# Adaptive-norm transformer with differential attention, convolution mixing and latent attention layers

A Trainium2 kernel in Tile, and a series of changes to it. Each change is traced through the code, then its result is given.

The kernel runs attention, convolution, pooling and feed-forward layers on 128-token tiles, with `dense` and `out_proj` as generators over weight pieces. `piece` loads weights by a chained sync-queue DMA into `raw` and splits them with ScalarE and VectorE into a high and a low part in `hl`. In `dense` and `out_proj`, TensorE accumulates three products of those parts in `acc` banks, while most transposes and small products use `aux` banks. Transposes and normalizations that can wait are appended to `self.later` as closures and traced later by `pop` and `flush`. Tile derives the waits from the traced order of reads and writes, so a read waits only for writers traced before it.

## The inputs

The reference program's inputs, by name, type and shape:

~~~text
x: float32 [1, 256, 1024]
c: float32 [1, 1024]
ctx: float32 [1, 256, 1024]
c_ctx: float32 [1024]
w_mod: float32 [2, 1024, 6144]
b_mod: float32 [2, 6144]
norm1_g: float32 [2, 1024]
w_in: float32 [2, 1024, 2304]
q_norm_g: float32 [2, 64]
k_norm_g: float32 [2, 64]
lambda_q1: float32 [2, 64]
lambda_k1: float32 [2, 64]
lambda_q2: float32 [2, 64]
lambda_k2: float32 [2, 64]
subln_g: float32 [2, 128]
pool_w: float32 [2, 4, 64, 64]
pool_scale: float32 [2, 256]
conv_dw_w: float32 [2, 31, 256]
conv_dw_b: float32 [2, 256]
conv_ln_g: float32 [2, 256]
conv_ln_b: float32 [2, 256]
w_out: float32 [2, 1024, 1024]
norm2_g: float32 [2, 1024]
w_ffn_in: float32 [2, 1024, 5632]
w_ffn_out: float32 [2, 2816, 1024]
positions_2: int32 [1, 256]
rel_bias_2: float32 [32, 8]
attn_norm_2: float32 [2, 1024]
w_in_2: float32 [2, 1024, 2208]
g_cq_2: float32 [2, 384]
g_ckv_2: float32 [2, 256]
w_uq_2: float32 [2, 384, 768]
w_ukv_2: float32 [2, 256, 1024]
g_mla_q_2: float32 [2, 96]
g_mla_k_2: float32 [2, 96]
g_dil_q_2: float32 [2, 64]
g_dil_k_2: float32 [2, 64]
w_out_2: float32 [2, 1024, 1024]
ffn_norm_2: float32 [2, 1024]
w_up_2: float32 [2, 1024, 5632]
conv_w_2: float32 [2, 3, 5632]
conv_b_2: float32 [2, 5632]
w_down_2: float32 [2, 2816, 1024]
~~~

## The kernel

This version passes the check below. Parts that the changes do not touch are left out, as marked.

~~~python
import math
from contextlib import ExitStack, nullcontext
import numpy as np
import concourse.bass as bass
import concourse.tile as tile
from concourse import mybir
F32 = mybir.dt.float32
F32R = mybir.dt.float32r
BF16 = mybir.dt.bfloat16
I32 = mybir.dt.int32
AF = mybir.ActivationFunctionType
ALU = mybir.AluOpType
AX = mybir.AxisListType
PSUM = mybir.MemoryType.PSUM if hasattr(mybir, "MemoryType") else bass.MemoryType.PSUM
DRAM = bass.MemoryType.DRAM
P = 128
D = 1024
KD = D // P
SEQ = 256
DEPTH = 2
GRID_W = 64
H1, HD = 4, 64
FF = 2816
NF = FF // P
EPS = 1e-6
CONV_K = 31
CPAD = CONV_K // 2
MH, MQK, MNOPE, MROPE = 8, 96, 64, 32
QL, KVL = 384, 256
DH = 8
THETA = 10000.0
MAGIC = float(0x5F3759DF)
RND = float(1.5 * 2 ** 23)
NEG = -1.0e30
LAG = 2
TAPS = 1.4
C_ID, C_COS, C_SIN, C_INVF, C_SELC, C_SELB, NCONST = 0, 128, 256, 384, 400, 402, 402 + 256
def _bucket(rel):
    nb, n = 16, np.abs(rel)
    max_exact = nb // 2
    large = max_exact + (
        np.log(np.maximum(n, 1).astype(np.float32) / np.float32(max_exact)) / np.float32(math.log(1024 / max_exact))
        * np.float32(nb - max_exact)
    ).astype(np.int32)
    large = np.minimum(large, nb - 1)
    return (rel > 0).astype(np.int32) * nb + np.where(n < max_exact, n, large)
def _constants():
    k = np.zeros((P, NCONST), np.float32)
    k[:, C_ID:C_ID + P] = np.eye(P, dtype=np.float32)
    t = np.arange(SEQ)
    half = HD // 2
    inv = np.float32(THETA) ** (-np.arange(0, half, 2, dtype=np.float32) / np.float32(half))
    ang = np.concatenate(
        [(t // GRID_W).astype(np.float32)[:, None] * inv, (t % GRID_W).astype(np.float32)[:, None] * inv], axis=-1)
    cos, sin = np.cos(ang).astype(np.float32), np.sin(ang).astype(np.float32)
    ci = np.repeat(cos, 2, axis=1)
    si = np.stack([-sin, sin], axis=-1).reshape(SEQ, HD)
    for tt in range(2):
        k[:, C_COS + tt * HD:C_COS + (tt + 1) * HD] = ci[tt * P:(tt + 1) * P]
        k[:, C_SIN + tt * HD:C_SIN + (tt + 1) * HD] = si[tt * P:(tt + 1) * P]
    mh = MROPE // 2
    k[:, C_INVF:C_INVF + mh] = np.float32(THETA) ** (-np.arange(mh, dtype=np.float32) / np.float32(mh))
    for s in range(2):
        for r in (s, s + 2):
            k[r, C_SELC + s] = 1.0
            k[r, C_SELB + s * P:C_SELB + (s + 1) * P] = 1.0
    band = np.zeros((SEQ, 4, SEQ), np.float32)
    for g, w in enumerate((2, 4, 8, 16)):
# ... lines 69 to 77 left out
    one[32] = np.where(cnt > 0, np.log(np.maximum(cnt, 1)), NEG)
    return {"k_main": k, "k_band": band.reshape(2, P, 4 * SEQ), "k_one": one}
class _Space:
    pass
class _Kernel:
    def __init__(self, ctx, tc, io, out):
# ... lines 84 to 87 left out
        pool = lambda name, bufs, **kw: ctx.enter_context(tc.tile_pool(name=name, bufs=bufs, **kw))
# ... lines 89 to 104 left out
    def nm(self, s):
        self.n += 1
        return f"{s}{self.n}"
    def A8(self, shape, dt=F32):
        return self.big.tile(shape, dt, tag="A8", name=self.nm("a8_"))
    def S4(self, shape, dt=F32):
        return self.s4.tile(shape, dt, tag="S4", name=self.nm("s4_"))
    def S2(self, shape, dt=F32):
        return self.s2.tile(shape, dt, tag="S2", name=self.nm("s2_"))
    def sm(self, n, dt=F32):
        assert n <= 32
        t = self.small.tile([P, 32], dt, tag="sm", name=self.nm("sm_"))
        return t[:, :n]
    def bank(self, pool="aux"):
        return getattr(self, pool).tile([P, 512], F32, tag=pool, name=self.nm(f"{pool}_"))
    def dma(self, dst, src):
        last = self.last
        with self.tc.issue_after(last) if last is not None else nullcontext():
            i = self.nc.sync.dma_start(dst, src)
        self.last = getattr(i, "ins", i)
    def mm(self, o, lhsT, rhs, start=True, stop=True):
        self.nc.tensor.matmul(o, lhsT, rhs, start=start, stop=stop)
    def rstd(self, ss, n, inv_d):
        g = self.nc.gpsimd
        v, y = self.sm(n), self.sm(n)
        g.tensor_scalar(v, ss, float(inv_d), EPS, op0=ALU.mult, op1=ALU.add)
        g.tensor_tensor(y, v, self.mhalf[:, :n], op=ALU.pow)
        return y
# ... lines 133 to 144 left out
    def pop(self, n=1):
        for _ in range(min(n, len(self.later))):
            self.later.pop(0)()
    def flush(self):
        self.pop(len(self.later))
    def load(self, view, a, b):
        n = a * b
        raw = self.wraw.tile([P, 1024], F32, tag="raw", name=self.nm("raw_"))
        self.dma(raw[:, :n].rearrange("p (a b) -> p a b", a=a), view)
        return raw
    def piece(self, view, a, b):
        nc = self.nc
        n = a * b
        raw = self.load(view, a, b)
        hl = self.whl.tile([P, 2, 1024], F32R, tag="hl", name=self.nm("hl_"))
        nc.scalar.copy(hl[:, 0, :n], raw[:, :n])
        nc.vector.tensor_sub(hl[:, 1, :n], raw[:, :n], hl[:, 0, :n].bitcast(F32))
        hi = hl[:, 0, :n].rearrange("p (a b) -> p a b", a=a)
        lo = hl[:, 1, :n].rearrange("p (a b) -> p a b", a=a)
        return hi, lo
    def wview(self, w, k0, nk, c0, c1):
        return w[k0 * P:(k0 + nk) * P, c0:c1].rearrange("(k p) c -> p k c", p=P)
    def dense(self, stat, nk, w, c0, c1, toks, evac, splits=None, kpp=None, early=False):
        n = c1 - c0
        splits = splits or [(0, n)]
        kpp = kpp or max(1, 1024 // n)
        banks = {(t, j): self.bank("acc") for t in toks for j in range(len(splits))}
        for k0 in range(0, nk, kpp):
            kn = min(kpp, nk - k0)
            hi, lo = self.piece(self.wview(w, k0, kn, c0, c1), kn, n)
            for t in toks:
                for kk in range(kn):
                    k = k0 + kk
                    for j, (s0, s1) in enumerate(splits):
                        o = banks[t, j][:, :s1 - s0]
                        self.mm(o, stat(0, k, t), hi[:, kk, s0:s1], start=(k == 0), stop=False)
                        self.mm(o, stat(0, k, t), lo[:, kk, s0:s1], start=False, stop=False)
                        self.mm(o, stat(1, k, t), hi[:, kk, s0:s1], start=False, stop=(k == nk - 1))
                if early and k0 == 0:
                    self.flush()
                if k0 + kn == nk:
                    for j, (s0, s1) in enumerate(splits):
                        evac(t, j, banks[t, j][:, :s1 - s0])
            if k0 + kn < nk:
                self.pop(-(-len(self.later) * kpp // (nk - k0 - kn)))
            yield
    def transpose4(self, srcs, rows=P):
        b = self.bank()
        for j, s in enumerate(srcs):
            self.nc.tensor.transpose(b[:rows, j * P:(j + 1) * P], s, self.ident)
        return b[:rows, :len(srcs) * P].rearrange("p (j t) -> p j t", t=P)
    def setup(self):
        nc, io = self.nc, self.io
        km = self.cst.tile([P, NCONST], F32, tag="km", name="km")
        nc.scalar.dma_start(km, io["k_main"])
        rows = self.S2([16, P])
        self.dma(rows[0:8, :], io["c"].rearrange("o (k p) -> (o k) p", p=P))
        self.dma(rows[8:16, :], io["c_ctx"].rearrange("(k p) -> k p", p=P))
        self.ident = km[:, C_ID:C_ID + P]
        self.cosI = km[:, C_COS:C_COS + P].rearrange("p (t d) -> p t d", t=2)
        self.sinS = km[:, C_SIN:C_SIN + P].rearrange("p (t d) -> p t d", t=2)
        self.invf = km[:, C_INVF:C_INVF + 16]
        self.selc = km[0:4, C_SELC:C_SELC + 2]
        self.selb = [km[0:4, C_SELB + s * P:C_SELB + (s + 1) * P] for s in range(2)]
        self.mean_w = self.cst.tile([P, P], F32, tag="mean_w", name="mean_w")
        nc.gpsimd.memset(self.mean_w, 1.0 / 256.0)
        self.mean_c = self.mean_w[:, 0:1]
        self.ones = self.cst.tile([P, P], F32, tag="ones", name="ones")
        nc.gpsimd.memset(self.ones, 1.0)
        self.mhalf = self.cst.tile([P, 32], F32, tag="mhalf", name="mhalf")
        nc.gpsimd.memset(self.mhalf, -0.5)
        b = self.bank()
        nc.tensor.transpose(b[:, :16], rows, self.ident[:16, :16])
        cc, th, si = self.sm(16), self.sm(16), self.sm(16)
        nc.vector.tensor_copy(cc, b[:, :16])
        nc.scalar.activation(th, cc, AF.Tanh, scale=0.5)
        nc.vector.tensor_scalar(cc, cc, 0.5, None, op0=ALU.mult)
        nc.vector.scalar_tensor_tensor(si, th, 1.0, cc, op0=ALU.add, op1=ALU.mult)
        self.cs = self.cst.tile([P, KD, 4], F32R, tag="cs", name="cs")
        self.csf = self.cst.tile([P, KD, 2], F32, tag="csf", name="csf")
        v = si.rearrange("p (s k) -> p k s", s=2)
        nc.vector.tensor_copy(self.csf, v)
        nc.vector.tensor_copy(self.cs[:, :, 0:2], v)
        nc.vector.tensor_sub(self.cs[:, :, 2:4], v, self.cs[:, :, 0:2].bitcast(F32))
    def columns(self, items, tag):
        nc = self.nc
        n = max(r + ap.shape[0] for r, ap, _ in items)
        rows = self.setp.tile([n, P], F32, tag=f"rows{tag[:3]}", name=self.nm("rows"))
        if any(ap.shape[1] < P for _, ap, _ in items):
            nc.gpsimd.memset(rows, 0.0)
        for r, ap, c in items:
            self.dma(rows[r:r + ap.shape[0], c:c + ap.shape[1]], ap)
        def turn():
            b = self.bank()
            nc.tensor.transpose(b[:, :n], rows, self.ident[:n, :n])
            cols = self.lay.tile([P, n], F32, tag=tag, name=self.nm(tag))
            nc.vector.tensor_copy(cols, b[:, :n])
            return cols
        return turn
    def ada_bias(self, l, part, dst):
        self.dma(dst, self.io["b_mod"][l:l + 1, part * D:(part + 1) * D].partition_broadcast(P))
    def ada_rows_native(self, l, part):
        banks = [self.bank("acc") for _ in range(2)]
# ... lines 248 to 287 left out
    def rows_to_cols(self, dst, bcol):
        rows, sel = self._rows
        for n in range(2):
            b = self.bank()
            for j in range(4):
                self.mm(b[:, 2 * j:2 * j + 2], rows[n][:, j * P:(j + 1) * P], sel)
            self.nc.vector.tensor_tensor(
                dst[:, 4 * n:4 * n + 4, :], b[:, 0:8].rearrange("p (k s) -> p k s", s=2),
                bcol[:, 4 * n:4 * n + 4].unsqueeze(2).to_broadcast([P, 4, 2]), op=ALU.add)
    def sums_to_cols(self, dst, bcol):
        for s, acc in self._accs.items():
            b = self.bank()
            for j in range(KD):
                self.mm(b[:, j:j + 1], acc[:, j * P:(j + 1) * P], self.ones[:, 0:1])
            self.nc.vector.tensor_add(dst[:, :, s], b[:, 0:KD], bcol)
    def rows_to_gates(self, gates):
        rows, _ = self._rows
        for n in range(2):
            for s, g in enumerate(gates):
                b = self.bank()
                self.mm(b, self.selb[s], rows[n])
                self.nc.vector.tensor_add(g[:, n * 512:(n + 1) * 512], g[:, n * 512:(n + 1) * 512], b)
    def sums_to_gates(self, gates):
        for s, acc in self._accs.items():
            for n in range(2):
                b = self.bank()
                self.mm(b, self.ones, acc[:, n * 512:(n + 1) * 512])
                self.nc.vector.tensor_add(
                    gates[s][:, n * 512:(n + 1) * 512], gates[s][:, n * 512:(n + 1) * 512], b)
    def gate(self, l, part, slot):
        g = self.gatep.tile([P, D], F32, tag=f"gate{slot}", name=self.nm("gate"), bufs=1)
        self.ada_bias(l, part, g)
        return g
    def half_square(self, x, h, ss):
        junk = self.junkp.tile([P, 512], BF16, tag="junk", name=self.nm("jk"))
        self.nc.scalar.activation(
            junk, x[:, h * 512:(h + 1) * 512], AF.Square, scale=D ** -0.5, accum_out=ss[:, h:h + 1])
    def mean_square(self, x):
        ss = self.sm(2)
        for h in range(2):
            self.half_square(x, h, ss)
        return self.halves_rstd(ss)
    def halves_rstd(self, ss, y=None):
        g, v, y = self.nc.gpsimd, self.sm(1), self.sm(1) if y is None else y
        g.tensor_scalar(v, ss[:, 0:1], ss[:, 1:2], EPS, op0=ALU.add, op1=ALU.add)
        g.tensor_tensor(y, v, self.mhalf[:, :1], op=ALU.pow)
        return y
    def parts(self, T):
        if T > 256:
            return [self.A8([P, 4, T], F32R) for _ in range(2)]
        t = self.A8([P, 2, 4, T], F32R)
        return [t[:, 0], t[:, 1]]
    def norm_out(self, T):
        if T <= 256:
            ts = [self.A8([P, 2, 4, T], F32R) for _ in range(2)]
            return [[t[:, 0], t[:, 1]] for t in ts]
        return [[self.A8([P, 4, T], F32R) for _ in range(2)] for _ in range(2)]
    def norm_front(self, x):
        xs, r = self.S4([P, D]), self.mean_square(x)
        for h in range(2):
            cs = slice(h * 512, (h + 1) * 512)
            self.nc.vector.tensor_scalar(xs[:, cs], x[:, cs], r, None, op0=ALU.mult)
        return xs
    def norm_back(self, x, t, G, S, out, halves=(0, 1)):
        nc = self.nc
        i = t * P
        for h in halves:
# ... lines 355 to 362 left out
            else:
# ... lines 364 to 372 left out
                nc.vector.tensor_sub(lo, tmp, hi.bitcast(F32))
    def norm_T(self, res, toks, G, S, out, scaled=True):
        for t in toks:
            self.norm_back(self.norm_front(res(t)) if scaled else res(t), t, G, S, out)
    def norm_step(self, res, G, S, out):
        def done(t):
            xs = self.norm_front(res(t))
            self.later.append(lambda: self.norm_back(xs, t, G, S, out))
        return done
# ... lines 382 to 390 left out
        def products(dst, h, hi, lo, c0, c1):
            for j in range(2):
                o = dst[j][:, c0:c1]
                for kk in range(4):
                    wh, wl = hi[:, kk, j * P:(j + 1) * P], lo[:, kk, j * P:(j + 1) * P]
                    self.mm(o, wh, hT[0][h][:, kk, c0:c1], start=(h == 0 and kk == 0), stop=False)
                    self.mm(o, wh, hT[1][h][:, kk, c0:c1], start=False, stop=False)
                    self.mm(o, wl, hT[0][h][:, kk, c0:c1], start=False, stop=(h == 1 and kk == 3))
# ... lines 399 to 443 left out
    def ffn_narrow(self, hT, w1, w2, act, evac, done):
# ... lines 445 to 461 left out
        for fp in range(NF // 2):
            yield from self.ffn_pair(hT, 256, w1, fp, act)
            hids[fp] = self._hid
            if 0 < fp < last:
                second([fp - 1], hids)
                yield
                yield
        second([last - 1, last], hids, True)
        yield
    def ffn_wide(self, hT, w1, w2, act, evac, done):
# ... lines 472 to 487 left out
        for fps in (range(0, 6), range(6, 11)):
            hids, prev = {}, None
            acc = [self.bank("acc") for _ in range(4)]
            for fp in fps:
# ... lines 492 to 496 left out
                prev = fp
            second(acc, [prev], hids, 0, False, True)
            yield
            acc = [self.bank("acc") for _ in range(4)]
            tail = 4 if fps[-1] == 10 else 1
            for fp in fps[:-tail]:
                second(acc, [fp], hids, 1, fp == fps[0], False)
                yield
            second(acc, list(fps[-tail:]), hids, 1, False, True)
            yield
    def setup1(self, l):
        nc, io = self.nc, self.io
        lam_init = 0.8 - 0.6 * math.exp(-0.3 * l)
        rows = lambda ap: ap.rearrange("(k p) -> k p", p=P)
        it, r, at = [], 0, {}
        for name, ap in (
            ("n1", rows(io["norm1_g"][l])), ("n2", rows(io["norm2_g"][l])), ("ps", rows(io["pool_scale"][l])),
            ("db", rows(io["conv_dw_b"][l])), ("lg", rows(io["conv_ln_g"][l])), ("lb", rows(io["conv_ln_b"][l])),
            ("dw", io["conv_dw_w"][l].rearrange("t (c p) -> (t c) p", p=P)), ("sg", io["subln_g"][l:l + 1, :]),
        ):
            it.append((r, ap, 0))
            at[name] = r
            r += ap.shape[0]
        for name in ("q_norm_g", "k_norm_g"):
            at[name] = r
            it.append((r, io[name][l:l + 1, :], 0))
            it.append((r, io[name][l:l + 1, :], HD))
            r += 1
        tcols = self.columns(it, f"c1_{l}")
        tbcol = self.columns([(0, rows(io["b_mod"][l]), 0)], f"cb_{l}")
        lay = lambda shape, tag: self.lay.tile(
            shape, F32, tag=tag if len(shape) == 4 and shape[1] == 2 or tag == "poolw" else f"{tag}{l}", name=f"{tag}{l}")
        gb = self.setp.tile([P, 6, HD], F32, tag="gb", name=self.nm("gb"))
        pw = lay([P, 2, P], "poolw")
        nc.gpsimd.memset(pw, 0.0)
        for j, name in enumerate(("q_norm_g", "k_norm_g", "lambda_q1", "lambda_q2", "lambda_k1", "lambda_k2")):
            self.dma(gb[:, j, :], io[name][l:l + 1, :].partition_broadcast(P))
        for g in range(4):
            o = (g % 2) * HD
            self.dma(pw[o:o + HD, g // 2, o:o + HD], io["pool_w"][l, g])
        S = _Space()
        def rest():
            cols, bcol = tcols(), tbcol()
            sg = lay([P, 1], "sg")
            nc.vector.tensor_scalar(sg, cols[:, at["sg"]:at["sg"] + 1], 1.0 - lam_init, None, op0=ALU.mult)
            ropeA, ropeB = lay([P, 2, 2, HD], "ropeA"), lay([P, 2, 2, HD], "ropeB")
            for j in range(2):
                for tt in range(2):
                    nc.vector.tensor_mul(ropeA[:, j, tt, :], self.cosI[:, tt, :], gb[:, j, :])
                    sv = self.sinS[:, tt, :].rearrange("p (i e) -> p i e", e=2)
                    gv = gb[:, j, :].rearrange("p (i e) -> p i e", e=2)
                    ov = ropeB[:, j, tt, :].rearrange("p (i e) -> p i e", e=2)
                    for e in range(2):
                        nc.vector.tensor_mul(ov[:, :, e], sv[:, :, e], gv[:, :, 1 - e])
            nc.vector.tensor_mul(gb[:, 2:4, :], gb[:, 2:4, :], gb[:, 4:6, :])
            lsum, lexp = self.sm(2), self.sm(2)
            nc.vector.tensor_reduce(lsum, gb[:, 2:4, :], AX.X, ALU.add)
            nc.scalar.activation(lexp, lsum, AF.Exp)
            nlam = lay([P, 1], "nlam")
            nc.vector.tensor_sub(nlam, lexp[:, 1:2], lexp[:, 0:1])
            nc.vector.tensor_scalar(nlam, nlam, -lam_init, None, op0=ALU.add)
            S.cols, S.bcol, S.sg, S.ropeA, S.ropeB, S.nlam = cols, bcol, sg, ropeA, ropeB, nlam
            S.col = lambda name, j=0: cols[:, at[name] + j:at[name] + j + 1]
            S.part = lambda p: bcol[:, p * KD:(p + 1) * KD]
        S.at, S.pw, S.rest = at, pw, rest
        S.mod = lay([P, 4, KD, 2], "mod")
        return S
    def modulation(self, S, l, which, gname):
        lay = lambda tag: self.lay.tile([P, 2, KD], F32, tag=f"{tag}{l}{which}", name=f"{tag}{l}{which}")
        G, Sv = lay("G"), lay("S")
        for s in range(2):
            self.nc.vector.scalar_tensor_tensor(
                G[:, s, :], S.mod[:, 2 * which + 1, :, s], 1.0, S.cols[:, S.at[gname]:S.at[gname] + KD],
                op0=ALU.add, op1=ALU.mult)
            self.nc.vector.tensor_copy(Sv[:, s, :], S.mod[:, 2 * which, :, s])
        return (lambda t: G[:, t // 2, :]), (lambda t: Sv[:, t // 2, :])
    def start(self):
        nc, io = self.nc, self.io
        rows = lambda ap: ap.rearrange("(k p) -> k p", p=P)
        cols = self.columns([(0, rows(io["norm1_g"][0]), 0), (KD, rows(io["b_mod"][0, 0:2 * D]), 0)], "c0_0")()
        nc.vector.tensor_scalar(cols[:, 2 * KD:], cols[:, 2 * KD:], 1.0, None, op0=ALU.add)
        res = [self.A8([P, 2, D]) for _ in range(2)]
        for t in range(4):
            nc.scalar.dma_start(res[t // 2][:, t % 2, :], io[("x", "ctx")[t // 2]][0, t % 2 * P:(t % 2 + 1) * P, :])
        xT = [self.A8([P, 4, 512]) for _ in range(2)]
        hT = self.norm_out(512)
        G = self.lay.tile([P, 2, KD], F32, tag="G00", name="G00")
        Sv = self.lay.tile([P, 2, KD], F32, tag="S00", name="S00")
        ps = self.bank("ob")
        banks = [[self.bank("acc") for _ in range(2)] for _ in range(2)]
        wm = io["w_mod"][0]
        def mod(c):
            rb, r = self.bank(), self.S2([4, 512])
            for half in range(2):
                hi, lo = self.piece(self.wview(wm, 4 * half, 4, D + c * 256, D + (c + 1) * 256), 4, 256)
                for kk in range(4):
                    k = 4 * half + kk
                    self.mm(rb[0:4, 0:256], self.cs[:, k, 0:4], hi[:, kk, :], start=(k == 0), stop=False)
                    self.mm(rb[0:2, 0:256], self.cs[:, k, 0:2], lo[:, kk, :], start=False, stop=(k == KD - 1))
            nc.scalar.copy(r[0:4, 0:256], rb[0:4, 0:256])
            for half in range(2):
                raw = self.load(self.wview(wm, 4 * half, 4, c * 256, (c + 1) * 256), 4, 256)
                raw = raw.rearrange("p (a b) -> p a b", a=4)
                for kk in range(4):
                    k = 4 * half + kk
                    self.mm(rb[0:2, 256:512], self.csf[:, k, :], raw[:, kk, :], start=(k == 0), stop=(k == KD - 1))
            nc.scalar.copy(r[0:2, 256:512], rb[0:2, 256:512])
            for j in range(2):
                k = 2 * c + j
                o = ps[:, 4 * k:4 * k + 4]
                self.mm(o[:, 0:2], r[0:4, j * P:(j + 1) * P], self.selc)
                nc.tensor.transpose(o[:, 2:4], r[0:2, 256 + j * P:256 + (j + 1) * P], self.ident[:2, :2])
                nc.vector.scalar_tensor_tensor(
                    G[:, :, k], o[:, 0:2], cols[:, 2 * KD + k:2 * KD + k + 1],
                    cols[:, k:k + 1].to_broadcast([P, 2]), op0=ALU.add, op1=ALU.mult)
                nc.vector.tensor_scalar(Sv[:, :, k], o[:, 2:4], cols[:, KD + k:KD + k + 1], None, op0=ALU.add)
        def turn():
            for t in range(4):
                x = res[t // 2][:, t % 2, :]
                nc.vector.tensor_scalar(x, x, self.mean_square(x), None, op0=ALU.mult)
                for h in range(2):
                    b = self.transpose4([x[:, (4 * h + j) * P:(4 * h + j + 1) * P] for j in range(4)])
                    dst = xT[h][:, :, t * P:(t + 1) * P]
                    if h == 0:
                        nc.vector.tensor_copy(dst, b)
                    else:
                        nc.scalar.copy(dst, b)
        def products(c):
            hi, lo = self.piece(self.wview(io["w_in"][0], 2 * c, 2, 1792, 2304), 2, 512)
            for j in range(2):
                k = 2 * c + j
                h, kk = k // 4, k % 4
                for s in range(2):
                    v = xT[h][:, kk, s * SEQ:(s + 1) * SEQ]
                    nc.vector.tensor_scalar(v, v, G[:, s, k:k + 1], Sv[:, s, k:k + 1], op0=ALU.mult, op1=ALU.add)
                nc.scalar.copy(hT[0][h][:, kk, :], xT[h][:, kk, :])
                nc.vector.tensor_sub(hT[1][h][:, kk, :], xT[h][:, kk, :], hT[0][h][:, kk, :].bitcast(F32))
                for ab in range(2):
                    for ct in range(2):
                        o, w = banks[ab][ct], slice(ab * 256 + ct * P, ab * 256 + (ct + 1) * P)
                        self.mm(o, hi[:, j, w], hT[0][h][:, kk, :], start=(k == 0), stop=False)
                        self.mm(o, hi[:, j, w], hT[1][h][:, kk, :], start=False, stop=False)
                        self.mm(o, lo[:, j, w], hT[0][h][:, kk, :], start=False, stop=(k == KD - 1))
        mod(0)
        turn()
        mod(1)
        products(0)
        S = self.setup1(0)
        mod(2)
        products(1)
        mod(3)
        products(2)
        products(3)
        S.rest()
        self.conv_room(2)
        for ct in range(2):
            self.conv_gate(ct, banks[0][ct], banks[1][ct], 512, 2)
        return S, hT
    def qk_chunk(self, S, which, stat, w_in, toks, dstT, rq, gname):
        nc = self.nc
        nt = len(toks)
        s = self.A8([P, nt, 512]) if nt > 2 else self.S4([P, nt, 512])
        ssq = self.sm(32)
        def evac(t, j, b):
            nc.scalar.copy(s[:, t, :], b)
            sq = self.S2([P, 512])
            nc.scalar.activation(sq, b, AF.Square)
            nc.vector.tensor_reduce(ssq[:, t * 8:(t + 1) * 8], sq.rearrange("p (g d) -> p g d", d=HD), AX.X, ALU.add)
# ... lines 665 to 682 left out
        def turn(t):
            b2 = self.transpose4([s[:, t, j * P:(j + 1) * P] for j in range(4)])
            d = dstT[:, :, t * P:(t + 1) * P]
            if t < 2:
                nc.scalar.copy(d, b2)
            else:
                nc.scalar.activation(d, b2, AF.Identity, scale=S.col(gname))
        c0 = which * 512
        yield from self.dense(stat, KD, w_in, c0, c0 + 512, toks, evac)
        r = self.rstd8(ssq[:, :8 * nt], 8 * nt, 1.0 / HD, HD ** -0.5 if which == 0 else 1.0)
        if which == 0:
            nc.vector.tensor_copy(rq[:, :nt, :], r.rearrange("p (t g) -> p t g", g=8))
        else:
            self.rk = r
        for t in toks:
            finish(t)
            self.later.append(lambda t=t: turn(t))
    def out_proj(self, mstat, w, T, evac, done, first=4):
        k1, k2 = first, 4 - first
        nt = T // P
        toks = range(nt)
        def mms(o, t, k, hi, lo, start, stop):
            self.mm(o, mstat(0, k, t), hi, start=start, stop=False)
            self.mm(o, mstat(0, k, t), lo, start=False, stop=False)
            self.mm(o, mstat(1, k, t), hi, start=False, stop=stop)
        if nt == 2:
            acc = [[self.bank("acc") for _ in range(2)] for _ in toks]
            cs = [slice(0, 512), slice(512, 1024)]
            for k in range(k1, k1 + 4):
                hi, lo = self.piece(self.wview(w, k, 1, 0, D), 1, D)
                for t in toks:
                    for n in range(2):
                        mms(acc[t][n], t, k, hi[:, 0, cs[n]], lo[:, 0, cs[n]], k == k1, False)
                yield
            ps = [[self.piece(self.wview(w, k, 2, n * 512, (n + 1) * 512), 2, 512) for k in (k2, k2 + 2)]
                  for n in range(2)]
            for t in toks:
                for n in range(2):
                    for k in range(4):
# ... lines 722 to 727 left out
        for n in range(2):
            acc = [self.bank("acc") for _ in toks]
            load = lambda k: self.piece(self.wview(w, k, 2, n * 512, (n + 1) * 512), 2, 512)
            if n == 0:
                for k0 in (k1, k1 + 2):
                    hi, lo = load(k0)
                    for t in toks:
                        for j in range(2):
                            mms(acc[t], t, k0 + j, hi[:, j, :], lo[:, j, :], k0 + j == k1, False)
                    yield
            ks = (k2, k2 + 2) if n == 0 else (k1, k1 + 2, k2, k2 + 2)
            ps = [load(k0) for k0 in ks]
            for t in toks:
                for i, k0 in enumerate(ks):
                    for j in range(2):
# ... lines 743 to 748 left out
    def layer1(self, l, S, xin, hT):
# ... lines 750 to 753 left out
        TQ = len(q_toks) * P
        streams = [0] if last else [0, 1]
        stat = lambda hl, k, t: hT[hl][k // 4][:, k % 4, t * P:(t + 1) * P]
        w_in = io["w_in"][l]
        mB = self.parts(TQ)
        if l > 0:
            conv = self.conv_proj(hT, w_in, TQ, len(streams))
            next(conv)
            self.flush()
# ... lines 763 to 765 left out
        for kt in range(2):
            self.dma(band[:, kt], io["k_band"][kt].rearrange("p (g t) -> p g t", g=4))
        qT = self.A8([P, H1, TQ])
        kT = self.A8([P, H1, 512])
        rq = self.lay.tile([P, 4, 8], F32, tag=f"rq{l}", name=f"rq{l}")
# ... lines 771 to 784 left out
        def add(gts):
            def evac(t, n, b):
                cs = slice(n * 512, (n + 1) * 512)
                tmp = self.S2([P, 512])
                nc.vector.tensor_mul(tmp, b, gts[t // 2][:, cs])
                r = res[t // 2][:, t % 2, cs]
                nc.vector.tensor_add(r, r, tmp)
            return evac
# ... lines 793 to 795 left out
            def side():
                yield from self.ada_rows_parts(l, 2)
                self.rows_to_gates(gates)
                for p, d in ((3, 2), (4, 3)):
                    yield from self.ada_rows_parts(l, p)
                    self.rows_to_cols(S.mod[:, d], S.part(p))
            rf = lambda t: res[t // 2][:, t % 2, :]
            out = self.out_proj(mstat, io["w_out"][l], TQ, add(gates), lambda t: done(t))
            def side_all():
                yield from side()
                for _ in range(2):
                    next(out)
                    yield
# ... lines 809 to 835 left out
            def done_ffn(t):
                if t == 0:
                    end["hT"] = self.norm_out(512)
                    end["step"] = self.norm_step(rf, *self.modulation(nxt[0], l + 1, 0, "n1"), end["hT"])
                end["step"](t)
# ... lines 841 to 869 left out
    def reload(self, name):
        r = self.A8([P, 2, D])
        for tt in range(2):
            self.dma(r[:, tt, :], self.io[name][0, tt * P:(tt + 1) * P, :])
        return r
    def weave(self, main, side, rate):
# ... lines 876 to 881 left out
        for _ in side:
            pass
    def pool_mix(self, S, stat, w_in, q_toks, band, mB):
        nc = self.nc
        def evac(s, b):
# ... lines 887 to 924 left out
    def conv_room(self, ns):
        nc = self.nc
        self.up = up = self.conv.tile([P, 2, ns, SEQ + 2 * CPAD], F32, tag="up", name=self.nm("up"))
        nc.gpsimd.memset(up[:, :, :, 0:CPAD], 0.0)
        nc.gpsimd.memset(up[:, :, :, CPAD + SEQ:], 0.0)
    def conv_gate(self, ct, a, b, T, ns):
        th = self.S2([P, T])
        self.nc.scalar.activation(th, b[:, :T], AF.Tanh, scale=0.5)
        self.nc.vector.scalar_tensor_tensor(
            self.up[:, ct, :, CPAD:CPAD + SEQ], th.rearrange("p (s t) -> p s t", s=ns), 1.0,
            a[:, :T].rearrange("p (s t) -> p s t", s=ns), op0=ALU.add, op1=ALU.mult)
    def conv_proj(self, hT, w_in, T, ns):
        self.conv_room(ns)
        for ct in range(2):
# ... lines 939 to 950 left out
    def conv_mix(self, S, T, ns, mB):
# ... lines 952 to 987 left out
        for ct in range(2):
# ... lines 989 to 996 left out
            yield
    def diff_attention(self, S, qT, kT, v, rq, toks, mA, lag):
        nc = self.nc
        obank, den = {}, {}
# ... lines 1001 to 1044 left out
            def turn():
                tb = self.transpose4([on[:, i, :] for i in range(H1)])
                hi, lo = (mA[q][:, :, t * P:(t + 1) * P] for q in range(2))
                nc.scalar.activation(hi, tb, AF.Identity, scale=S.sg)
                nc.vector.scalar_tensor_tensor(lo, tb, S.sg, hi.bitcast(F32), op0=ALU.mult, op1=ALU.subtract)
# ... lines 1050 to 1062 left out
    def setup2(self):
        nc, io = self.nc, self.io
        pr = self.small.tile([2, P], I32, tag="posr", name="posr", bufs=1)
        self.dma(pr, io["positions_2"].rearrange("o (t p) -> (o t) p", p=P))
        rb = self.small.tile([33, 8], F32, tag="relb", name="relb", bufs=1)
# ... lines 1068 to 1073 left out
        prf = self.small.tile([2, P], F32, tag="posf", name="posf", bufs=1)
# ... lines 1075 to 1097 left out
        self.mcos = self.lay.tile([P, 2, 16], F32, tag="mcos", name="mcos")
        self.msin = self.lay.tile([P, 2, 16], F32, tag="msin", name="msin")
# ... lines 1100 to 1109 left out
        dr = self.dram.tile([8, P, 511], F32, tag="dbias", name="dbias")
# ... lines 1111 to 1121 left out
    def prepare2(self, l):
# ... lines 1123 to 1139 left out
        gb = self.setp.tile([P, 2, MROPE], F32, tag="gb2", name=self.nm("gb"))
        for j, name in enumerate(("g_mla_q_2", "g_mla_k_2")):
            self.dma(gb[:, j, :], io[name][l:l + 1, MNOPE:MQK].partition_broadcast(P))
        S = _Space()
        def rest():
            ca, cb = ta(), tb()
            lay = lambda shape, tag: self.lay.tile(shape, F32, tag=f"{tag}{l}", name=f"{tag}{l}")
# ... lines 1147 to 1166 left out
    def norm2(self, xres, space, end):
        ss = {}
        def done(t, n):
# ... lines 1170 to 1176 left out
            if n == 1:
                name = self.nm("rs")
                end["rs"][t] = self.halves_rstd(ss[t], self.lay.tile([P, 1], F32, tag=name, name=name))
            self.later.append(lambda: self.norm_back(x, t, lambda t: gain, None, end["hT"], (n,)))
        return done
    def layer2(self, l, S, xres, bias, begin):
# ... lines 1183 to 1187 left out
        lay = lambda shape, tag: self.lay.tile(shape, F32, tag=f"{tag}{l}", name=f"{tag}{l}")
        def rope(x, which, t, heads):
# ... lines 1190 to 1195 left out
            nc.vector.tensor_add(x, x, tmp)
        res = lambda t: xres[:, t, :]
        stat = lambda hl, k, t: hT[hl][k // 4][:, k % 4, t * P:(t + 1) * P]
        w_in = io["w_in_2"][l]
        mm, rstd = self.mm, self.rstd8
        lat = self.A8([P, 2, QL + KVL + MROPE])
        lat = {t: lat[:, t, :] for t in toks}
        ms, skr = {t: self.sm(2) for t in toks}, {t: self.sm(1) for t in toks}
        def square(b, t, n, out):
            jk = self.junkp.tile([P, 512], BF16, tag="junk", name=self.nm("jk"))
            nc.scalar.activation(jk[:, :n], b, AF.Square, scale=rs[t], accum_out=out)
        latT = [self.A8([P, 5, SEQ], F32R) for _ in range(2)]
        def turn_latent(t, q, j0, j1, g):
# ... lines 1209 to 1212 left out
            for j in range(j0, j1):
# ... lines 1214 to 1216 left out
                nc.vector.scalar_tensor_tensor(
                    lo, b[:, j - j0, :], gc, hi.bitcast(F32), op0=ALU.mult, op1=ALU.subtract)
        rl = {t: {} for t in toks}
        def ev_cq(t, j, b):
            nc.scalar.activation(lat[t][:, 0:QL], b, AF.Identity, scale=rs[t])
            square(b, t, QL, ms[t][:, 0:1])
            rl[t][0] = self.rstd(ms[t][:, 0:1], 1, 1.0 / QL)
            self.later.append(lambda: turn_latent(t, 0, 0, 3, "cq"))
        def ev_ckv(t, j, b):
            nc.scalar.activation(lat[t][:, QL:], b, AF.Identity, scale=rs[t])
            square(b[:, 0:KVL], t, KVL, ms[t][:, 1:2])
            square(b[:, KVL:], t, MROPE, skr[t])
            rl[t][1] = self.rstd(ms[t][:, 1:2], 1, 1.0 / KVL)
            self.later.append(lambda: turn_latent(t, 1, 3, 5, "ckv"))
            rope(lat[t][:, QL + KVL:].unsqueeze(1), 1, t, 1)
        dT = self.A8([P, 2, 4, SEQ])
        dqT, dkT = dT[:, 0], dT[:, 1]
        drq = lay([P, 2, 8], "drq")
        def dil_chunk(which, c0, dstT):
            sv = self.S4([P, 2, 512])
            def evac(t, j, b):
# ... lines 1238 to 1247 left out
                def turn():
                    b2 = self.transpose4([s[:, j * P:(j + 1) * P] for j in range(4)])
                    d = dstT[:, :, t * P:(t + 1) * P]
                    if which == 0:
                        nc.scalar.copy(d, b2)
                    else:
                        nc.scalar.activation(d, b2, AF.Identity, scale=dgain)
                self.later.append(turn)
            yield from self.dense(stat, KD, w_in, c0, c0 + 512, toks, evac)
        base = QL + KVL + MROPE
        lstat = lambda hl, k, t: latT[hl][:, k, t * P:(t + 1) * P]
        qT, kT = self.A8([P, MH, SEQ]), self.A8([P, MH, SEQ])
# ... lines 1260 to 1262 left out
        def ev_q(t, j, b):
# ... lines 1264 to 1275 left out
            def turn(g):
                b2 = self.transpose4([qs[t][:, 4 * g + i, :] for i in range(4)], rows=MQK)
                nc.scalar.copy(qT[0:MQK, 4 * g:4 * g + 4, t * P:(t + 1) * P], b2)
            for g in range(2):
                self.later.append(lambda g=g: turn(g))
        def ev_kv(t, j, b):
# ... lines 1282 to 1293 left out
            if j == 0:
                return
            nc.vector.tensor_scalar(ssk[t], ssk[t], skr[t], None, op0=ALU.add)
            r8 = rstd(ssk[t], 8, 1.0 / MQK)
            nc.vector.tensor_mul(
                ks[t][:, :, 0:MNOPE], ks[t][:, :, 0:MNOPE], r8.unsqueeze(2).to_broadcast([P, MH, MNOPE]))
            nc.vector.tensor_mul(
                ks[t][:, :, MNOPE:], lat[t][:, QL + KVL:].unsqueeze(1).to_broadcast([P, MH, MROPE]),
                r8.unsqueeze(2).to_broadcast([P, MH, MROPE]))
            def turn(g):
                b2 = self.transpose4([ks[t][:, 4 * g + i, :] for i in range(4)], rows=MQK)
                nc.scalar.activation(
                    kT[0:MQK, 4 * g:4 * g + 4, t * P:(t + 1) * P], b2, AF.Identity, scale=kgain[0:MQK])
            for g in range(2):
                self.later.append(lambda g=g: turn(g))
        def drain(g):
            for _ in g:
                pass
        drain(self.dense(stat, KD, w_in, 0, QL, toks, ev_cq, kpp=2))
        drain(self.dense(stat, KD, w_in, QL, base, toks, ev_ckv, kpp=2))
        drain(self.dense(lstat, 3, io["w_uq_2"][l], 0, 768, toks, ev_q, splits=[(0, 384), (384, 768)]))
        drain(self.dense(lambda hl, k, t: lstat(hl, 3 + k, t), 2, io["w_ukv_2"][l], 0, D, toks, ev_kv,
                         splits=[(0, 512), (512, 1024)]))
        drain(dil_chunk(0, base, dqT))
        mix = [self.A8([P, 8, SEQ], F32R) for _ in range(2)]
        turned = []
        def attention(q_of, k_of, rqt, bias_of, vi):
            st = {}
            def front(t, hp):
                if hp == 0:
                    st[t] = [None, self.sm(8)]
                d = st[t][1]
                sb = self.bank().rearrange("p (h k) -> p h k", h=2)
                for i in range(2):
                    mm(sb[:, i, :], q_of(hp + 2 * i, t), k_of(hp + 2 * i))
                p, mx, nm = self.S2([P, 2, SEQ]), self.sm(2), self.sm(2)
                rr = rqt[:, t, hp:hp + 3:2]
# ... lines 1331 to 1369 left out
                def turn():
                    tb = self.transpose4([on[:, j * P:(j + 1) * P] for j in range(4)])
                    hi, lo = (mix[q][:, 4 * vi:4 * vi + 4, t * P:(t + 1) * P] for q in range(2))
                    nc.scalar.copy(hi, tb)
                    nc.vector.tensor_sub(lo, tb, hi.bitcast(F32))
                    turned.append(t)
                self.later.append(turn)
            run = []
            for t in toks:
                for hp in (0, 1, 4, 5):
                    run.append(front(t, hp))
# ... lines 1381 to 1388 left out
        def main():
            yield from attention(
                lambda h, t: qT[0:MQK, h, t * P:(t + 1) * P], lambda h: kT[0:MQK, h, :], mrq, None, 0)
            yield from attention(
                lambda h, t: dqT[sl(h), h // 2, t * P:(t + 1) * P], lambda h: dkT[sl(h), h // 2, :], drq,
                lambda h, t: bias[t][:, h, :], 1)
        def ev_add(t, n, b):
            cs = slice(n * 512, (n + 1) * 512)
            nc.vector.tensor_add(res(t)[:, cs], res(t)[:, cs], b)
        out = self.out_proj(lambda hl, k, t: mix[hl][:, k, t * P:(t + 1) * P],
                            io["w_out_2"][l], SEQ, ev_add, lambda t: done(t), first=0)
        def side():
            yield from dil_chunk(1, base + 512, dkT)
            self.flush()
            yield from self.dense(
                stat, KD, w_in, base + 1024, base + 1536, toks,
                lambda t, j, b: nc.scalar.activation(vv[:, 1, t, :], b, AF.Identity, scale=rs[t]))
            while len(turned) < 2:
# ... lines 1407 to 1412 left out
        hT2 = self.norm_out(SEQ)
        done = self.norm_step(res, lambda t: S.cols("fn", KD), None, hT2)
        drain(out)
        self.flush()
        nxt, end = [], {}
# ... lines 1418 to 1438 left out
_INS = [
# ... lines 1440 to 1445 left out
def kernel(**inputs):
# ... lines 1447 to 1454 left out
    for full, a in arrays.items():
        io[full[3:-5]] = nc.dram_tensor(full, a.shape, mybir.dt.from_np(a.dtype), kind="ExternalInput").ap()
    out = nc.dram_tensor("out_0_dram", (1, SEQ, D), F32, kind="ExternalOutput").ap()
# ... lines 1458 to 1463 left out
~~~

## The check

Each version is built for the chip and then run in the instruction-level simulator with its race detector on. The run must end, and the outputs must be finite and agree with the reference within bounds. A version can fail by a data race (a PSUM bank conflict among them), a semaphore race, a deadlock, NaN or inf, wrong values, a read of memory that it has not written, or a refusal by the build. The simulator fills memory that was never written with NaN and refuses most reads of bytes that still belong to an earlier tile. Tile gives a tile its slot at its first write; tiles of one tag take their slots in the order in which the code first writes them, while other ready work may be reordered; a deadlock over slots is found when the kernel is built.

## Change 1, to the kernel above

This one passes the check and is taken as given; some later changes start from it.

~~~diff
--- before.py
+++ after.py
@@ -34,7 +34,7 @@
 NEG = -1.0e30
 LAG = 2
 TAPS = 1.4
-C_ID, C_COS, C_SIN, C_INVF, C_SELC, C_SELB, NCONST = 0, 128, 256, 384, 400, 402, 402 + 256
+C_ID, C_SELC, C_COS, C_SIN, C_INVF, C_SELB, NCONST = 0, 128, 130, 258, 386, 402, 402 + 256
 def _bucket(rel):
     nb, n = 16, np.abs(rel)
     max_exact = nb // 2
@@ -196,10 +196,11 @@
     def setup(self):
         nc, io = self.nc, self.io
         km = self.cst.tile([P, NCONST], F32, tag="km", name="km")
-        nc.scalar.dma_start(km, io["k_main"])
+        nc.scalar.dma_start(km[:, :C_COS], io["k_main"][:, :C_COS])
         rows = self.S2([16, P])
         self.dma(rows[0:8, :], io["c"].rearrange("o (k p) -> (o k) p", p=P))
         self.dma(rows[8:16, :], io["c_ctx"].rearrange("(k p) -> k p", p=P))
+        self.late = lambda: nc.scalar.dma_start(km[:, C_COS:], io["k_main"][:, C_COS:])
         self.ident = km[:, C_ID:C_ID + P]
         self.cosI = km[:, C_COS:C_COS + P].rearrange("p (t d) -> p t d", t=2)
         self.sinS = km[:, C_SIN:C_SIN + P].rearrange("p (t d) -> p t d", t=2)
@@ -573,11 +574,9 @@
     def start(self):
         nc, io = self.nc, self.io
         rows = lambda ap: ap.rearrange("(k p) -> k p", p=P)
-        cols = self.columns([(0, rows(io["norm1_g"][0]), 0), (KD, rows(io["b_mod"][0, 0:2 * D]), 0)], "c0_0")()
-        nc.vector.tensor_scalar(cols[:, 2 * KD:], cols[:, 2 * KD:], 1.0, None, op0=ALU.add)
         res = [self.A8([P, 2, D]) for _ in range(2)]
-        for t in range(4):
-            nc.scalar.dma_start(res[t // 2][:, t % 2, :], io[("x", "ctx")[t // 2]][0, t % 2 * P:(t % 2 + 1) * P, :])
+        def xload(t):
+            self.dma(res[t // 2][:, t % 2, :], io[("x", "ctx")[t // 2]][0, t % 2 * P:(t % 2 + 1) * P, :])
         xT = [self.A8([P, 4, 512]) for _ in range(2)]
         hT = self.norm_out(512)
         G = self.lay.tile([P, 2, KD], F32, tag="G00", name="G00")
@@ -586,6 +585,7 @@
         banks = [[self.bank("acc") for _ in range(2)] for _ in range(2)]
         wm = io["w_mod"][0]
         def mod(c):
+            nonlocal cols
             rb, r = self.bank(), self.S2([4, 512])
             for half in range(2):
                 hi, lo = self.piece(self.wview(wm, 4 * half, 4, D + c * 256, D + (c + 1) * 256), 4, 256)
@@ -594,13 +594,22 @@
                     self.mm(rb[0:4, 0:256], self.cs[:, k, 0:4], hi[:, kk, :], start=(k == 0), stop=False)
                     self.mm(rb[0:2, 0:256], self.cs[:, k, 0:2], lo[:, kk, :], start=False, stop=(k == KD - 1))
             nc.scalar.copy(r[0:4, 0:256], rb[0:4, 0:256])
+            if c == 0:
+                xload(0)
+                turns = self.columns([(0, rows(io["norm1_g"][0]), 0), (KD, rows(io["b_mod"][0, 0:2 * D]), 0)], "c0_0")
             for half in range(2):
                 raw = self.load(self.wview(wm, 4 * half, 4, c * 256, (c + 1) * 256), 4, 256)
+                if c == 0:
+                    xload(1 + half)
                 raw = raw.rearrange("p (a b) -> p a b", a=4)
                 for kk in range(4):
                     k = 4 * half + kk
                     self.mm(rb[0:2, 256:512], self.csf[:, k, :], raw[:, kk, :], start=(k == 0), stop=(k == KD - 1))
             nc.scalar.copy(r[0:2, 256:512], rb[0:2, 256:512])
+            if c == 0:
+                xload(3)
+                cols = turns()
+                nc.vector.tensor_scalar(cols[:, 2 * KD:], cols[:, 2 * KD:], 1.0, None, op0=ALU.add)
             for j in range(2):
                 k = 2 * c + j
                 o = ps[:, 4 * k:4 * k + 4]
@@ -637,8 +646,10 @@
                         self.mm(o, hi[:, j, w], hT[0][h][:, kk, :], start=(k == 0), stop=False)
                         self.mm(o, hi[:, j, w], hT[1][h][:, kk, :], start=False, stop=False)
                         self.mm(o, lo[:, j, w], hT[0][h][:, kk, :], start=False, stop=(k == KD - 1))
+        cols = None
         mod(0)
         turn()
+        self.late()
         mod(1)
         products(0)
         S = self.setup1(0)
~~~

## Change 2, to the kernel above

~~~diff
--- before.py
+++ after.py
@@ -1309,7 +1309,7 @@
         def drain(g):
             for _ in g:
                 pass
-        drain(self.dense(stat, KD, w_in, 0, QL, toks, ev_cq, kpp=2))
+        drain(self.dense(stat, KD, w_in, 0, QL, toks, ev_cq, kpp=2, early=True))
         drain(self.dense(stat, KD, w_in, QL, base, toks, ev_ckv, kpp=2))
         drain(self.dense(lstat, 3, io["w_uq_2"][l], 0, 768, toks, ev_q, splits=[(0, 384), (384, 768)]))
         drain(self.dense(lambda hl, k, t: lstat(hl, 3 + k, t), 2, io["w_ukv_2"][l], 0, D, toks, ev_kv,
~~~

The change passes `early=True` to the first `dense` call of `layer2`, so the deferred work in `self.later` is flushed inside the first weight piece. Two things are to be checked: whether the `hT` parts that the matmuls before `self.flush()` read are already written, and whether the flushed closures can obtain their `aux` banks while the `acc` banks are held.

With `kpp=2` and one split, `dense` traces six matmuls for the first token tile, three for each of k = 0 and 1, and then calls `self.flush()`. Without the flag, the first `self.pop` stands after the token loop, so all twelve matmuls of that piece, for both token tiles, precede any closure run here. The kernel above thus already relies on the `hT` parts for k = 0 and 1 being written before entry. The six are a subset of the twelve, and every later matmul has at least as many closures in front of it, so no read loses its writer.

The accumulators use `self.bank("acc")`; `transpose4` uses `self.bank()`, the separate `aux` tag. Without the flag, the pops after k0 = 0, 2 and 4 run a third, half and all of what remains, with both accumulators open until `evac` at k0 = 6. The flush runs the same closures in the same order with only the first token tile's bank written, so it asks for no more. Either way they precede the first write of `lat` in `ev_cq`.

Verdict: it passes the check.

Result: the version passed the check.

## Change 3, on top of change 1

~~~diff
--- before.py
+++ after.py
@@ -200,7 +200,7 @@
         rows = self.S2([16, P])
         self.dma(rows[0:8, :], io["c"].rearrange("o (k p) -> (o k) p", p=P))
         self.dma(rows[8:16, :], io["c_ctx"].rearrange("(k p) -> k p", p=P))
-        self.late = lambda: nc.scalar.dma_start(km[:, C_COS:], io["k_main"][:, C_COS:])
+        self.late = lambda: nc.scalar.dma_start(km[:, C_ID + P:], io["k_main"][:, C_ID + P:])
         self.ident = km[:, C_ID:C_ID + P]
         self.cosI = km[:, C_COS:C_COS + P].rearrange("p (t d) -> p t d", t=2)
         self.sinS = km[:, C_SIN:C_SIN + P].rearrange("p (t d) -> p t d", t=2)
~~~

The change starts the transfer in `self.late` at column `C_ID + P` instead of `C_COS`, so it also covers the two `self.selc` columns. Two things are to be checked: whether the write of the `self.selc` columns by `self.late()` is ordered against the matmuls in `mod` that read them, and whether the two loads together fill every column of `km` that is read.

`mod(0)` traces two matmuls that read `self.selc`, columns 128 and 129, one for each `j`. `self.late()` follows and now writes columns 128 to 657, so it overlaps both those reads and the first load. Tile records both conflicts: the DMA waits for the two matmuls and for the first load's semaphore. The Trainium skill's page "DMA: Bandwidth & Descriptors" names the completion semaphore as what orders one DMA behind another. The six such matmuls of `mod(1)` to `mod(3)` are traced later and wait for the new DMA. Nothing traced before `self.late()` needs its data, and the ScalarE copies into `r` that feed the two matmuls are traced before it, so the waits form no circle. Both transfers take these columns from the same indices of `io["k_main"]`, so the selector keeps its values.

The first load fills columns 0 to 129 and the second 128 to 657. Together they cover all 658 columns of `NCONST`, up to the last one of `self.selb`.

Verdict: it passes the check.

Result: the version passed the check.

## Change 4, on top of change 1

~~~diff
--- before.py
+++ after.py
@@ -196,7 +196,7 @@
     def setup(self):
         nc, io = self.nc, self.io
         km = self.cst.tile([P, NCONST], F32, tag="km", name="km")
-        nc.scalar.dma_start(km[:, :C_COS], io["k_main"][:, :C_COS])
+        nc.scalar.dma_start(km[:, C_ID:C_ID + P], io["k_main"][:, C_ID:C_ID + P])
         rows = self.S2([16, P])
         self.dma(rows[0:8, :], io["c"].rearrange("o (k p) -> (o k) p", p=P))
         self.dma(rows[8:16, :], io["c_ctx"].rearrange("(k p) -> k p", p=P))
~~~

The change ends the first `km` load in `setup` at column `C_ID + P` instead of `C_COS`, leaving the transfer in `self.late` as it was. Two things are to be checked: whether the identity columns are loaded before the first transpose reads `self.ident`, and whether the columns of `self.selc` are written before the matmuls in `mod` read them.

The first load now writes `km[:, C_ID:C_ID + P]`, columns 0 to 127. `self.ident` is exactly that range. The first transpose in `setup`, `nc.tensor.transpose(b[:, :16], rows, self.ident[:16, :16])`, is traced after this DMA and waits for it, so the identity is in place.

`self.selc` is `km[0:4, C_SELC:C_SELC + 2]`, and in the version it starts from `C_SELC` is 128 and `C_COS` is 130. The first load ends before column 128, and the transfer in `self.late` begins at column 130. Columns 128 and 129 belong to neither transfer. `mod(0)` reaches `self.mm(o[:, 0:2], r[0:4, j * P:(j + 1) * P], self.selc)` at `j` = 0, before `self.late()` is even called. The operand is 4 partitions by 2 columns, eight values without any writer, so there is no write for the matmul to wait on. It reads bytes of `km` that were never written. `G` is computed from that product.

Verdict: it reads memory that it has not written, or goes out of bounds.

Result: the version read memory that it had not written, or went out of bounds.

~~~text
RuntimeError: Attempt to read data for sbuf tensor km_102 (id: 6) accessed memory that's uninitialized
~~~
